# A change to a kernel

A Trainium2 kernel in Tile. Each change is traced through the code before it is run; then its result is given, and at the end why.

## The inputs

From the reference program:

~~~python
D_MODEL = 1024
BATCH = 1
SEQ = 256
DEPTH = 2
HEAD_DIM = 64
A_HEADS = 8
B_HEADS = 8
M_HEADS = 4
M_HEAD_DIM = 128
BRANCH_WIDTH = 512
N_BRANCH = 3
MOBA_BLOCK = 256
MOBA_TOPK = 3
IDX_HEADS = 8
IDX_DIM = 64
IDX_TOPK_MAX = 256
N_MEM = 256
ROPE_THETA = 500000.0
ROT_FRACTION = 4
Q_BLOCK = 128
RMS_EPS = 1e-6
IN_WIDTHS = (
    BRANCH_WIDTH, BRANCH_WIDTH, BRANCH_WIDTH, BRANCH_WIDTH,
    BRANCH_WIDTH, BRANCH_WIDTH, BRANCH_WIDTH, BRANCH_WIDTH,
    IDX_HEADS * IDX_DIM, IDX_DIM, IDX_HEADS,
    BRANCH_WIDTH, BRANCH_WIDTH,
    N_BRANCH * D_MODEL,
)
IN_COLS = sum(IN_WIDTHS)
GLA_HEADS = 4
GLA_WIDTH = GLA_HEADS * HEAD_DIM
GLA_GATE_RANK = 16
GLA_TAU = 16.0
GLA_CHUNK = 64
RWKV_HEADS = 4
RWKV_WIDTH = RWKV_HEADS * HEAD_DIM
RWKV_DECAY_RANK = 64
RWKV_ICLR_RANK = 64
RWKV_VRES_RANK = 32
RWKV_GATE_RANK = 160
RWKV_GN_EPS = 64e-5
NSA_HEADS = 8
NSA_KV_HEADS = 2
NSA_WIDTH = NSA_HEADS * HEAD_DIM
NSA_KV_WIDTH = NSA_KV_HEADS * HEAD_DIM
NSA_CMP_BLOCK = 32
def setup_inputs(seed=0):
    out = dict(first_inputs(seed))
    for name, value in second_inputs(seed + 1).items():
        if name != "x":
            out[name + "_2"] = value
    return out
def setup_inputs(seed=0):
    import zlib
    import numpy as np
    out = dict(_drawn_inputs(seed))
    spreads = {}
    factors = {'norm_g': 3.803,
     'mem_norm_g': 8.0,
     'final_g': 2.699,
     'gla_w_a2_2': 3.524,
     'gla_b_a_2': 8.0,
     'gla_ln_w_2': 7.358,
     'gla_ln_b_2': 8.0,
     'rwkv_mu_vres_2': 3.957,
     'rwkv_w2_2': 8.0,
     'rwkv_a0_2': 8.0,
     'rwkv_v0_2': 8.0,
     'rwkv_k_k_2': 40.163,
     'rwkv_k_a_2': 6.683,
     'rwkv_ln_w_2': 8.0,
     'rwkv_ln_b_2': 33.752,
     'nsa_pos_k_2': 64.0,
     'nsa_pos_v_2': 47.053}
    for name, (base, spread) in spreads.items():
        noise = np.random.default_rng([zlib.crc32(name.encode()), seed]).standard_normal(out[name].shape)
        drawn = base * np.exp(spread * noise) if base else spread * noise
        out[name] = jnp.asarray(drawn.astype(out[name].dtype))
    for name, factor in factors.items():
        out[name] = (out[name] * factor).astype(out[name].dtype)
    return out
~~~

## The kernel

This version passes the check below. Parts that the changes do not touch are left out, as marked.

~~~python
from contextlib import ExitStack, contextmanager
import numpy as np
import concourse.bass as bass
import concourse.tile as tile
from concourse import mybir
F32 = mybir.dt.float32
F32R = mybir.dt.float32r
BF16 = mybir.dt.bfloat16
AF = mybir.ActivationFunctionType
ALU = mybir.AluOpType
AX = mybir.AxisListType
PSUM = bass.MemoryType.PSUM
NEG = -1e30
S = 256
D = 1024
DEPTH = 2
FFN = 2816
W1 = [512] * 8 + [512, 64, 8, 512, 512, 3072]
O1 = np.concatenate([[0], np.cumsum(W1)]).tolist()
(A_Q, A_K, A_V, A_G, B_Q, B_K, B_V, B_G, I_Q, I_K, I_W, M_Q, M_G, MIX) = range(14)
def _lay(w):
    k, c = w.shape
    return w.reshape(k // 128, 128, c).transpose(1, 0, 2).reshape(128, -1)
def stream_plan():
    plan = []
    def proj(tag, get, k, cols):
        for u in range(0, k, 512):
            n = min(512, k - u)
            plan.append((f"{tag}.{u // 512}", n // 128 * cols,
                         lambda i, get=get, u=u, n=n: _lay(get(i)[u:u + n])))
    for l in range(DEPTH):
        def win(a, b, l=l):
            return lambda i: i["w_in"][l][:, a:b]
        for h, (a, b) in enumerate(((O1[I_W], O1[I_W + 1]), (O1[I_K], O1[I_K + 1]))):
            proj(f"iq{l}.{h}", lambda i, l=l, h=h, a=a, b=b: np.concatenate(
                [i["w_in"][l][:, O1[I_Q] + 256 * h:O1[I_Q] + 256 * h + 256], i["w_in"][l][:, a:b]], 1), D, 256 + b - a)
        for nm, s in (("bq", B_Q), ("bk", B_K), ("bv", B_V), ("bg", B_G), ("aq", A_Q), ("ak", A_K), ("av", A_V),
                      ("ag", A_G), ("mq", M_Q), ("mg", M_G)):
            proj(f"{nm}{l}", win(O1[s], O1[s] + 512), D, 512)
        proj(f"mk{l}", lambda i, l=l: i["w_mem_kv"][l][:, :512], D, 512)
        proj(f"mv{l}", lambda i, l=l: i["w_mem_kv"][l][:, 512:], D, 512)
        for g in range(2):
            for b in range(3):
                o = O1[MIX] + 1024 * b + 512 * g
                proj(f"mix{l}.{b}.{g}", win(o, o + 512), D, 512)
            for b in range(3):
                proj(f"br{l}.{b}.{g}", lambda i, l=l, b=b, g=g: i["w_branch"][l][b][:, 512 * g:512 * g + 512],
                     512, 512)
        for u in range(4):
            plan.append((f"wo{l}.{u}", 2048, lambda i, l=l, u=u: _lay(i["w_out"][l][256 * u:256 * u + 256])))
    gla, rw, nsa = 0, 1040, 2096
    for l in range(DEPTH):
        def cols(*rs, l=l):
            return lambda i: np.concatenate([i["w_in_2"][l][:, a:b] for a, b in rs], 1)
        def tail(i, l=l):
            w = i["w_in_2"][l]
            vres = i["w_in_vres_2"][l - 1] if l else np.zeros((D, 32), np.float32)
            return np.concatenate([w[:, rw + 1024:rw + 1056], vres, w[:, 1024:1040]], 1)
        proj(f"r1{l}", cols((rw, rw + 512)), D, 512)
        proj(f"r2{l}", cols((rw + 512, rw + 1024)), D, 512)
        proj(f"r3{l}", tail, D, 80)
        proj(f"g1{l}", cols((0, 512)), D, 512)
        proj(f"g2{l}", cols((512, 1024)), D, 512)
        qcols = [(nsa + 64 * h, nsa + 64 * h + 64) for h in HEADS]
        proj(f"n1{l}", cols(*qcols), D, 512)
        kv = lambda k: (nsa + 512 + 128 * k, nsa + 640 + 128 * k)
        proj(f"n2{l}", cols(kv(0), kv(2), kv(4), kv(1)), D, 512)
        def n3(i, l=l, kv=kv):
            w = i["w_in_2"][l]
            g = w[:, nsa + 1280:nsa + 1304].reshape(D, 8, 3)[:, HEADS].transpose(0, 2, 1).reshape(D, 24)
            return np.concatenate([w[:, slice(*kv(3))], w[:, slice(*kv(5))], g], 1)
        proj(f"n3{l}", n3, D, 280)
        for nm in ("k", "v"):
            for u in range(4):
                plan.append((f"c{nm}{l}.{u}", 1024,
                             lambda i, l=l, nm=nm, u=u: _lay(i[f"nsa_w{nm}1_2"][l][512 * u:512 * u + 512])))
        def wo(i, l=l):
            w = i["w_out_2"][l]
            return np.concatenate([w[:512]] + [w[512 + 64 * h:576 + 64 * h] for h in HEADS], 0)
        for u in range(4):
            plan.append((f"wo2{l}.{u}", 2048, lambda i, u=u, wo=wo: _lay(wo(i)[256 * u:256 * u + 256])))
        for j in range(11):
            proj(f"gu{l}.{j}", lambda i, l=l, j=j: np.concatenate(
                [i[n][l][:, 256 * j:256 * j + 256] for n in ("ffn_w_gate_2", "ffn_w_up_2")], 1), D, 512)
            plan.append((f"dn{l}.{j}", 2048, lambda i, l=l, j=j: _lay(i["ffn_w_down_2"][l][256 * j:256 * j + 256])))
    return plan
HEADS = [0, 4, 1, 5, 2, 6, 3, 7]
PLAN = stream_plan()
OFF = {}
_o = 0
for _n, _c, _f in PLAN:
    OFF[_n] = (_o, _c)
    _o += 128 * _c
STREAM = _o
def consts():
    c = {}
    pos = np.arange(S, dtype=np.float32)[:, None]
    inv = (np.float32(500000.0) ** (-np.arange(8, dtype=np.float32) / np.float32(8))).astype(np.float32)
    ang = pos * inv[None]
    cos, sin = np.cos(ang), np.sin(ang)
    r1 = np.concatenate([cos, cos, -sin, sin], 1)
    c["rope1"] = r1.reshape(2, 128, 32).transpose(1, 0, 2).reshape(128, 64)
    c["ident"] = np.eye(128)
    k = np.arange(128)
    half = 32
    inv = (np.float32(10000.0) ** (-np.arange(half, dtype=np.float32) / np.float32(half))).astype(np.float32)
    ang = pos * inv[None]
    cos, sin = np.cos(ang), np.sin(ang)
    r2 = np.concatenate([cos, cos, -sin, sin], 1)
    c["rope2"] = r2.reshape(2, 128, 128).transpose(1, 0, 2).reshape(128, 256)
    i, j = np.arange(128)[:, None], np.arange(128)[None, :]
    c["mstrict"] = np.concatenate([i < j, i <= j], 1)
    def lvl(m):
        return (i // (2 * m) == j // (2 * m)) & (i % (2 * m) >= m) & (j % (2 * m) < m)
    c["minv"] = np.concatenate([lvl(1) | (i == j)] + [lvl(m) for m in (2, 4, 8, 16, 32)], 1)
    c["mgla"] = np.concatenate([lvl(m).T for m in (1, 2, 4, 8, 16, 32, 64)], 1)
    c["ones64"] = i // 64 == j // 64
    cb = 16 * np.arange(15)[None] + 31
    ok = np.concatenate([(cb <= np.arange(128)[:, None] + 128 * t).astype(np.float32) for t in range(2)], 1)
    c["cmpok"] = ok
    c["cmpneg"] = np.where(ok > 0, 0.0, NEG)
    c["causal"] = np.where(k[None, :] <= k[:, None], 0.0, 1.0)
    return {n: np.ascontiguousarray(v.astype(np.float32)) for n, v in c.items()}
CONST = consts()
class Kern:
    def __init__(self, ctx, tc, ap):
        self.tc, self.nc, self.ap = tc, tc.nc, ap
        pool = lambda n, b, **k: ctx.enter_context(tc.tile_pool(name=n, bufs=b, **k))
        self.cp = pool("const", 1)
        self.wh = pool("whi", 4)
        self.wl = pool("wlo", 4)
        self.wr = pool("raw", 3)
        self.sm = pool("small", 4)
        self.pp, self.pr, self.pa, self.pg = (pool(n, b, space=PSUM) for n, b in (("pp", 2), ("pr", 2), ("pa", 3), ("pg", 1)))
        self.turn = 0
        nc = self.nc
        self.x = []
        for tt in range(2):
            t = self.cp.tile([128, D], F32, name=f"x{tt}")
            nc.sync.dma_start(t, ap["x"][0, 128 * tt:128 * tt + 128, :])
            self.x.append(t)
        self.c = {}
        self.load_consts(self.cp, ("ident", "rope1"))
        self.ident = self.c["ident"]
        self.identb = self.cp.tile([128, 128], BF16, name="identb")
        nc.vector.tensor_copy(self.identb, self.ident)
        self.negb = self.cp.tile([128, 128], BF16, name="negb")
        nc.vector.tensor_scalar(self.negb, self.ident, NEG, None, op0=ALU.mult)
        self.causb = self.cp.tile([128, 128], BF16, name="causb")
        self.load_cast("causal", self.causb)
        self.mhalf = self.cp.tile([128, 16], F32, name="mhalf")
        nc.vector.memset(self.mhalf, -0.5)
        self.one = self.cp.tile([128, 1], F32, name="one")
        nc.vector.memset(self.one, 1.0)
        self.ln10 = self.cp.tile([128, 1], F32, name="ln10")
        nc.vector.memset(self.ln10, float(10 * np.log(2.0)))
    def load_consts(self, pool, names):
        for n in names:
            t = pool.tile(list(CONST[n].shape), mybir.dt.from_np(CONST[n].dtype), name="c_" + n)
            self.nc.scalar.dma_start(t, self.ap["c_" + n])
            self.c[n] = t
    def load_cast(self, n, dst):
        w = CONST[n].shape[1]
        t = self.wr.tile([128, 1024], F32, name="raw")[:, :w]
        self.nc.scalar.dma_start(t, self.ap["c_" + n])
        self.nc.vector.tensor_copy(dst, t)
    @contextmanager
    def block(self, bufs):
        self.bufs = bufs
        with ExitStack() as ctx:
            pool = lambda n, b, **k: ctx.enter_context(self.tc.tile_pool(name=n, bufs=b, **k))
            self.act = pool("act", 1)
            yield
    def u(self, name, *shape, dt=F32):
        tag = TAGS.get(name, name)
        if tag in BUFS0:
            return self.cp.tile([128] + list(shape or (512,)), dt, name=name, tag=tag, bufs=BUFS0[tag])
        return self.act.tile([128] + list(shape or (512,)), dt, name=name, tag=tag, bufs=self.bufs.get(tag, 1))
    def c3(self, name):
        return self.u(name, 2, 256)
    def bank(self, pool, *shape):
        return pool.tile([128] + list(shape or (512,)), F32, name="ps", tag="ps")
    def ps(self, *shape):
        return self.bank(self.pa, *shape)
    def psg(self, *shape):
        return self.bank(self.pg, *shape)
    def psr(self, *shape):
        return self.bank(self.pr, *shape)
    def accs(self):
        return [[self.bank(p) for p in (self.pp, self.pr)] for tt in range(2)]
    def tt_(self, out, a, b, op):
        self.nc.vector.tensor_tensor(out=out, in0=a, in1=b, op=op)
    def stt(self, out, a, s, b, op0, op1, **k):
        self.nc.vector.scalar_tensor_tensor(out, a, s, b, op0=op0, op1=op1, **k)
    def unit(self, name, piece=1024, tag=None):
        nc = self.nc
        off, n = OFF[name]
        src = self.ap["stream"][off:off + 128 * n].rearrange("(p n) -> p n", p=128)
        parts = []
        piece = 512 if tag else piece
        for a in range(0, n, piece):
            b = min(n, a + piece)
            if tag:
                hi, lo = (self.act.tile([128, 512], F32R, name=w, tag=tag, bufs=self.bufs[tag]) for w in ("xhi", "xlo"))
            else:
                hi, lo = self.wh.tile([128, 1024], F32R, name="whi"), self.wl.tile([128, 1024], F32R, name="wlo")
            raw = self.wr.tile([128, 1024], F32, name="raw")[:, :b - a]
            nc.sync.dma_start(raw, src[:, a:b])
            nc.scalar.copy(hi[:, :b - a], raw)
            self.tt_(lo[:, :b - a], raw, hi[:, :b - a].bitcast(F32), ALU.subtract)
            parts.append((hi, lo))
        def cols(a, n):
            h, l = parts[a // piece]
            a %= piece
            return h[:, a:a + n], l[:, a:a + n]
        return cols
    def mm3(self, out, a, b, start, stop):
        mm = self.nc.tensor.matmul
        mm(out, a[0], b[0], start=start, stop=False)
        mm(out, a[0], b[1], start=False, stop=False)
        mm(out, a[1], b[0], start=False, stop=stop)
    def next_pool(self):
        self.turn ^= 1
        return (self.pr, self.pp)[self.turn]
    def proj_tok(self, xT, tag, cols, done, pool, skew=False, then=None, hold=()):
        args = [(tag, cols, done, pool)] + ([then] if then else [])
        ps, ws = [], []
        for i, (tag, cols, _, pool) in enumerate(args):
            ps.append([self.bank(p) for p in (pool if isinstance(pool, tuple) else (pool, pool))])
            ws.append([self.unit(f"{tag}.{u}", 1024 // cols * cols, hold[u] if i and u < len(hold) else None) for u in range(2)])
        order = [(0, kc, tt) for kc in range(8) for tt in range(2)]
        m = 4 * len(hold)
        if skew:
            order = [(i, kc, tt) for tt in range(2) for i in range(len(args)) for kc in range(m if i else 8)]
        order += [(1, kc, tt) for kc in range(m, 8) for tt in range(2) if then]
        for i, kc, tt in order:
            _, cols, done, _ = args[i]
            self.mm3(ps[i][tt][:, :cols], xT.tok(kc, tt), ws[i][kc // 4](kc % 4 * cols, cols), kc == 0, kc == 7)
            if kc == 7:
                done(tt, ps[i][tt])
    def proj_feat(self, tag, xT, done, pool, kch=8):
        ps = [self.bank(p, 2, 256) for p in (pool if isinstance(pool, tuple) else (pool, pool))]
        ws = [self.unit(f"{tag}.{u}") for u in range(kch // 4)]
        for kc in range(kch):
            for c in range(4):
                self.mm3(ps[c // 2][:, c % 2, :], ws[kc // 4](kc % 4 * 512 + 128 * c, 128), xT.both(kc),
                         kc == 0 and c % 2 == 0, kc == kch - 1 and c % 2 == 1)
        for p in range(2):
            done(p, ps[p])
    def out_proj(self, tags, parts, ps, ws, first=0, n=None, skew=0):
        n = n or len(tags)
        def go(i, w, tt):
            h, lo = parts[i]
            sl = slice(128 * tt, 128 * tt + 128)
            for kk in range(2):
                for cg in range(2):
                    self.mm3(ps[tt][cg], (h[:, kk, sl], lo[:, kk, sl]), w(1024 * kk + 512 * cg, 512),
                             first + i + kk == 0, first + i == n - 1 and kk == 1)
        w = [ws[i] if i in ws else self.unit(t) for i, t in enumerate(tags)]
        m = len(tags) - skew
        order = [(i, tt) for i in range(m) for tt in range(2)] + [(i, tt) for tt in range(2) for i in range(m, len(tags))]
        for i, tt in order:
            go(i, w[i], tt)
    def split(self, src, h, l, scale=1.0):
        nc = self.nc
        if scale == 1.0:
            nc.scalar.copy(h, src)
            self.tt_(l, src, h.bitcast(F32), ALU.subtract)
        else:
            nc.scalar.activation(h, src, AF.Copy, scale=scale)
            self.stt(l, src, scale, h.bitcast(F32), ALU.mult, ALU.subtract)
    def transposed(self, ps, srcs):
        pt = ps(4, 128)
        for j, s in enumerate(srcs):
            self.nc.tensor.transpose(pt[:, j], s, self.ident)
        return pt[:, :len(srcs)]
    def transp(self, src, dst, tt):
        pt = self.transposed(self.psg, [src[:, 128 * j:128 * j + 128] for j in range(4)])
        self.nc.scalar.copy(dst[:, :, 128 * tt:128 * tt + 128], pt)
    def bcast(self, ap_row):
        t = [self.u("row") for cg in range(2)]
        for cg in range(2):
            self.nc.scalar.dma_start(t[cg], ap_row[512 * cg:512 * cg + 512].partition_broadcast(128))
        return t
    def rms(self, xs, g, xT, ps=None, out=None):
        nc = self.nc
        for tt in range(2):
            x = xs[tt]
            ss = self.sm.tile([128, 2], F32, name="ss")
            o = out[tt] if out is not None else self.u("xn", D)
            for cg in range(2):
                cs = slice(512 * cg, 512 * cg + 512)
                if ps is not None:
                    self.tt_(x[:, cs], ps[tt][cg], x[:, cs], ALU.add)
                nc.scalar.activation(xT.h[cg][:, :, 128 * tt:128 * tt + 128], x[:, cs].rearrange("p (c s) -> p c s", c=4), AF.Square,
                                     accum_out=ss[:, cg:cg + 1])
            ms = self.sm.tile([128, 2], F32, name="ms")
            self.tt_(ms[:, 0:1], ss[:, 0:1], ss[:, 1:2], ALU.add)
            nc.vector.tensor_scalar(ms[:, 1:2], ms[:, 0:1], 1.0 / D, 1e-6, op0=ALU.mult, op1=ALU.add)
            rs = self.sm.tile([128, 1], F32, name="rs")
            nc.gpsimd.tensor_tensor(out=rs, in0=ms[:, 1:2], in1=self.mhalf[:, 0:1], op=ALU.pow)
            for cg in range(2):
                cs = slice(512 * cg, 512 * cg + 512)
                self.stt(o[:, cs], x[:, cs], rs, g[cg], ALU.mult, ALU.mult)
                if xT is not None:
                    xT.put(o[:, cs], cg, tt)
    def deep_norm(self, x, ps, w, b, xT=None, out=None):
        nc = self.nc
        for tt in range(2):
            t = [self.u("dn") for cg in range(2)]
            st = self.sm.tile([128, 2, 6], F32, name="dn_s")
            for cg in range(2):
                cs = slice(512 * cg, 512 * cg + 512)
                self.stt(t[cg], x[tt][:, cs], ALPHA, ps[tt][cg], ALU.mult, ALU.add)
                nc.vector.bn_stats(out=st[:, cg], in_=t[cg])
            mv = self.sm.tile([128, 4], F32, name="dn_m")
            nc.vector.bn_aggr(out=mv[:, 0:2], in_=st.rearrange("p a b -> p (a b)"))
            nc.vector.tensor_scalar(mv[:, 2:3], mv[:, 1:2], 1e-5, None, op0=ALU.add)
            nc.gpsimd.tensor_tensor(out=mv[:, 3:4], in0=mv[:, 2:3], in1=self.mhalf[:, 0:1], op=ALU.pow)
            for cg in range(2):
                self.stt(t[cg], t[cg], mv[:, 0:1], w[cg], ALU.subtract, ALU.mult)
            for cg in range(2):
                cs = slice(512 * cg, 512 * cg + 512)
                self.stt(x[tt][:, cs], t[cg], mv[:, 3:4], b[cg], ALU.mult, ALU.add)
                if xT is not None:
                    xT.put(x[tt][:, cs], cg, tt)
                if out is not None:
                    nc.sync.dma_start(out[0, 128 * tt:128 * tt + 128, cs], x[tt][:, cs])
    def rope1(self, tt, ps, nh, dst):
        tab = self.c["rope1"][:, 32 * tt:32 * tt + 32]
        p3 = ps[:, :64 * nh].rearrange("p (h d) -> p h d", d=64)
        d3 = dst.rearrange("p (h d) -> p h d", d=64)
        self.nc.scalar.copy(d3[:, :, 16:], p3[:, :, 16:])
        t1 = self.u("ro1", 8, 16)[:, :nh]
        t2 = self.u("ro2", 8, 16)[:, :nh]
        bc = lambda a, n: tab[:, None, a:a + n].to_broadcast([128, nh, n])
        self.tt_(t1, p3[:, :, :16], bc(0, 16), ALU.mult)
        self.tt_(t2[:, :, 0:8], p3[:, :, 8:16], bc(16, 8), ALU.mult)
        self.tt_(t2[:, :, 8:16], p3[:, :, 0:8], bc(24, 8), ALU.mult)
        self.tt_(d3[:, :, :16], t1, t2, ALU.add)
    def rope_proj(self, tag, hT, name, skew=False):
        dst = self.u(name, 4, 256)
        def done(tt, ps):
            q = self.u("rq")
            self.rope1(tt, ps, 8, q)
            self.transp(q, dst, tt)
        self.proj_tok(hT, tag, 512, done, self.next_pool(), skew)
        return dst
    def tok_proj(self, wtag, xT, name, done=None):
        dst = [self.u(name) for tt in range(2)]
        def d(tt, ps):
            if done is None:
                self.nc.scalar.copy(dst[tt], ps)
            else:
                done(dst[tt], ps)
        self.proj_tok(xT, wtag, 512, d, self.next_pool())
        return dst
    def silu2(self, dst, ps):
        t = self.u("tg")
        self.nc.scalar.activation(t, ps, AF.Tanh, scale=0.5)
        self.stt(dst, t, 1.0, ps, ALU.add, ALU.mult)
    def softmax_pv(self, sv, heads, nk, scale, vt, o, ocol, den, first, last):
        nc = self.nc
        nh = len(heads)
        mx = self.sm.tile([128, 4], F32, name="mx")
        nc.vector.tensor_reduce(out=mx[:, :nh], in_=sv, axis=AX.X, op=ALU.max)
        nb = self.sm.tile([128, 4], F32, name="nb")
# ... lines 368 to 401 left out
    def gate_out(self, o, den, g2, nh, ysT, tt):
        rd = self.sm.tile([128, 8], F32, name="rd")
        self.nc.vector.reciprocal(rd[:, :nh], den[:, :nh])
        y = self.u("yb")
        d = 512 // nh
        self.tt_(y.rearrange("p (h d) -> p h d", h=nh), o.rearrange("p (h d) -> p h d", h=nh),
                 rd[:, :nh, None].to_broadcast([128, nh, d]), ALU.mult)
        self.tt_(y, y, g2, ALU.mult)
        ysT.put(y, 0, tt, 0.5)
    def index_mask(self, iqT, ikT, wi, tt):
# ... lines 412 to 439 left out
        m8 = self.sm.tile([128, 8], F32, name="m8")
# ... lines 441 to 457 left out
        def proj():
            mk = self.u("mk", 4, 256)
            self.proj_feat(f"mk{l}", mT, lambda p, ps: nc.scalar.copy(mk[:, 2 * p:2 * p + 2, :], ps), self.next_pool())
            return mk, self.tok_proj(f"mv{l}", mT, "mv")
        return proj
    def attend(self, qT, kT, v, g2, ysT, masks):
        for tt in range(2):
            o = self.ps()
            den = self.sm.tile([128, 8], F32, name="den")
            self.causal_attn(qT[:, :, 128 * tt:128 * tt + 128], lambda pr, h, n: kT[pr, h // 2, :n], lambda k, h: v[k][:, 64 * h:64 * h + 64],
                             tt, o, den, masks and masks[tt])
            self.gate_out(o, den, g2[tt], 8, ysT, tt)
    def attend_mem(self, mq, mk, mv, g2, ysT):
        for tt in range(2):
            o = self.ps()
            den = self.sm.tile([128, 8], F32, name="den")
            for hp in range(2):
                s3 = self.ps(2, 256)
                for i in range(2):
                    h = 2 * hp + i
                    self.nc.tensor.matmul(s3[:, i], mq[:, h, 128 * tt:128 * tt + 128], mk[:, h, :], start=i == 0, stop=i == 1)
                self.softmax_pv(s3, [2 * hp, 2 * hp + 1], 2, 128 ** -0.5, lambda k, h: mv[k][:, 128 * h:128 * h + 128],
                                o, lambda h: slice(128 * h, 128 * h + 128), den, hp == 0, hp == 1)
            self.gate_out(o, den, g2[tt], 4, ysT, tt)
    def block1_layer(self, l, hT, mem):
# ... lines 483 to 485 left out
        ikT = self.act.tile([128, 256], F32, name="ikT")
        wi = [self.sm.tile([128, 8], F32, name="wi") for tt in range(2)]
# ... lines 488 to 506 left out
        def branch(n, masks):
            qT = self.rope_proj(f"{n}q{l}", hT, "qT")
            kT = self.rope_proj(f"{n}k{l}", hT, "kT")
            v = self.tok_proj(f"{n}v{l}", hT, "v")
            g2 = self.tok_proj(f"{n}g{l}", hT, "g", self.silu2)
            y = Feat(self, 4, "ys")
            self.attend(qT, kT, v, g2, y, masks)
            return y
# ... lines 515 to 530 left out
                def up(p, ps, gi=gi, b=b):
                    t = gts[gi][p]
                    self.stt(t, t, 1.0, ps, ALU.add, ALU.mult)
                    i = 2 * gi + p
                    if b:
                        self.tt_(acc[i], acc[i], t, ALU.add)
                    else:
                        acc[i] = t
# ... lines 539 to 547 left out
    def shifted(self, ps, mu, nu, out, np_=128):
        for c, o in enumerate(out):
            p = ps[:np_, c]
            self.nc.scalar.activation(o, p, AF.Copy, scale=nu[:, c:c + 1])
            self.stt(o[:, 1:256], p[:, 0:255], mu[:, c:c + 1], o[:, 1:256], ALU.mult, ALU.add)
    def rwkv_inputs(self, l, xT, P, hp):
        R = {n: self.c3("r_" + n) for n in "rkv"}
        wg = self.c3("r_wg")
        wa, g0 = wg[:, 0], wg[:, 1]
        tl = self.act.tile([128, 256], F32, name="r_tail")
        outs = {(1, 0): R["r"], (1, 1): R["k"], (2, 0): R["v"], (2, 1): wg}
        def done(g):
            def f(p, ps):
                m = 4 * (g - 1) + 2 * p
                self.shifted(ps, P[:, P_MU + m:P_MU + m + 2], hp[:, 10 + m:12 + m], [outs[g, p][:, 0], outs[g, p][:, 1]])
            return f
# ... lines 564 to 571 left out
    def low_rank(self, psum, P, off, r0, r1, rhs):
        ps = psum(2, 256)
        for c in range(2):
            self.nc.tensor.matmul(ps[:, c], P[r0:r1, off + 128 * c:off + 128 * c + 128], rhs[r0:r1], start=c == 0, stop=c == 1)
        return ps
    def tanh_half(self, ps, hb):
        t = self.c3("th")
        for c in range(2):
            self.nc.scalar.activation(t[:, c], ps[:, c], AF.Tanh, bias=hb[:, c:c + 1], scale=0.5)
        return t
    def head_norm(self, o, eps, wb, name):
        nc = self.nc
        h8 = lambda a: a.rearrange("p t (h d) -> p (t h) d", d=64)
        sm = self.sm.tile([128, 4, 8], F32, name="hn")
# ... lines 586 to 599 left out
    def rwkv(self, l, R, wa, g0, tl, P, hp, rows, out):
# ... lines 601 to 613 left out
        ref = self.sm.tile([128, 2, 2], F32, name="r_ref")
# ... lines 615 to 624 left out
        G = self.sm.tile([128, 2], F32, name="r_G")
# ... lines 626 to 650 left out
        AR = [self.c3("r_AR") for _ in range(2)]
# ... lines 652 to 673 left out
        bs = self.sm.tile([128, 8], F32, name="r_bs")
# ... lines 675 to 681 left out
        def products(tt, nm, st):
            for j in range(2):
                pr = slice(64 * j, 64 * j + 64)
                ps = self.psr(2, 2, 128)
                for c in range(2):
                    mm(ps[:, c], st[pr, c, 128 * tt:128 * tt + 128], ar4[tt][pr, :, c, :], start=c == 0, stop=c == 1)
                m = self.u("r_M", 2, 2, 128)
                self.tt_(m, ps, mst, ALU.mult)
                M[tt][nm, j] = m
# ... lines 691 to 713 left out
        for q in range(1, 6):
            X = []
# ... lines 716 to 751 left out
        for tt in both:
            n = 64 * (tt + 1)
            WU = self.u("r_WU", 4, 128)
# ... lines 755 to 767 left out
        tiles = [(TM[tt], M[tt], WUs[tt], V[tt]) for tt in both]
# ... lines 769 to 779 left out
        Z = self.act.tile([128, 2, 2, 64], F32, name="r_Z")
# ... lines 781 to 796 left out
        for tt in range(2):
            tm, M, WU, V = tiles[tt]
            if tt:
# ... lines 800 to 803 left out
                RW = self.u("r_RW", 2, 128)
# ... lines 805 to 812 left out
            self.tt_(y[:, tt], yp.rearrange("p h d -> p (h d)"), yv[:, tt], ALU.add)
        yn = self.head_norm(y, 64e-5, rows[1], "r_yn")
        self.tt_(yn, yn, out, ALU.add)
        self.tt_(out, yn, g2, ALU.mult)
    def out_feat(self, ys, scale):
        h, lo = self.u("oh", 2, 256, dt=F32R), self.u("ol", 2, 256, dt=F32R)
        for tt in range(2):
            pt = self.transposed(self.ps, [ys[tt][:, 128 * c:128 * c + 128] for c in range(2)])
            sl = slice(128 * tt, 128 * tt + 128)
            self.split(pt, h[:, :, sl], lo[:, :, sl], scale)
        return h, lo
# ... lines 824 to 826 left out
        def done(p, ps):
            if p == 0:
                nc.scalar.mul(q, ps, 0.125)
            else:
                nc.scalar.copy(k, ps)
        self.proj_feat(f"g1{l}", xT, done, self.pp)
        v, g2 = self.c3("g_v"), self.c3("g_g")
        def done2(tt, ps):
            nc.scalar.copy(v[:, tt], ps[:, 0:256])
            nc.scalar.activation(g2[:, tt], ps[:, 256:512], AF.Tanh, scale=0.5)
            self.stt(g2[:, tt], g2[:, tt], 1.0, ps[:, 256:512], ALU.add, ALU.mult)
# ... lines 838 to 854 left out
    def gla(self, ins, b, rows, out):
# ... lines 856 to 859 left out
        ST = [self.u("g_S", 2, 2, 128) for j in range(2)]
# ... lines 861 to 870 left out
        for lv in range(8):
# ... lines 872 to 875 left out
            E = self.c3("g_E")
# ... lines 877 to 898 left out
        for h in range(4):
# ... lines 900 to 903 left out
            mm(o[:, 1, hs], off[:, j, c], v[:, 0, hs], start=False, stop=h == 3)
        yn = self.head_norm(o, 1e-5, rows[0], "g_yn")
        self.tt_(out, yn, g2, ALU.mult)
    def rope2(self, tt, ps, nh, dst):
        tab = self.c["rope2"][:, 128 * tt:128 * tt + 128]
        p3 = ps[:, :64 * nh].rearrange("p (h d) -> p h d", d=64)
        d3 = dst[:, :64 * nh].rearrange("p (h d) -> p h d", d=64)
        t = self.u("ro")
        t3 = t[:, :64 * nh].rearrange("p (h d) -> p h d", d=64)
        bc = lambda a, n: tab[:, None, a:a + n].to_broadcast([128, nh, n])
        self.tt_(d3, p3, bc(0, 64), ALU.mult)
        self.tt_(t3[:, :, 0:32], p3[:, :, 32:64], bc(64, 32), ALU.mult)
        self.tt_(t3[:, :, 32:64], p3[:, :, 0:32], bc(96, 32), ALU.mult)
        self.tt_(d3, d3, t3, ALU.add)
    def nsa_inputs(self, l, xT):
        nc = self.nc
        kT = {n: self.act.tile([128, 256], F32, name=f"n_k{n}") for n in "sw"}
        KX = {n: self.act.tile([128, 2, 128], F32, name=f"n_x{n}") for n in "kv"}
        vt = {n: [self.act.tile([128, 128], F32, name=f"n_v{n}{tt}") for tt in range(2)] for n in "sw"}
        gc = [self.sm.tile([128, 24], F32, name="n_gc") for tt in range(2)]
# ... lines 924 to 940 left out
        def vdone(tt, ps):
            for i, n in enumerate("sw"):
                nc.scalar.copy(vt[n][tt], ps[:, 128 * i:128 * i + 128])
            nc.scalar.activation(gc[tt], ps[:, 256:280], AF.Tanh, scale=0.5)
            nc.vector.tensor_scalar(gc[tt], gc[tt], 1.0, 0.5, op0=ALU.add, op1=ALU.mult)
        qT = [self.u("n_qT", 4, 128) for tt in range(2)]
        def qdone(tt, ps):
            t = self.u("n_q")
            self.rope2(tt, ps, 8, t)
            nc.scalar.copy(qT[tt], self.transposed(self.ps, [t[:, 128 * j:128 * j + 128] for j in range(4)]))
# ... lines 951 to 953 left out
    def nsa_compress(self, l, KX, P):
# ... lines 955 to 957 left out
        for n, po in (("k", P_POSK), ("v", P_POSV)):
            X = self.u("n_X", 16, 2, 15)
# ... lines 960 to 962 left out
            X = X.rearrange("p c g b -> p c (g b)")
# ... lines 964 to 979 left out
            hd = self.act.tile([128, 2, 2, 16], F32, name=f"n_hid{n}")
# ... lines 981 to 984 left out
        kc = self.act.tile([128, 2, 15], F32, name="n_kc")
# ... lines 986 to 993 left out
        nc.gpsimd.memset(hv, 0.0)
        for j in range(4):
            nc.gpsimd.tensor_copy(hv[:, :, :, j, 0:16], hid["v"])
        ps = self.ps(2, 64)
        for g in range(2):
            for hc in range(2):
                mm(ps[:, g], hv[:, hc, g], P[:, P_W2V + 128 * hc:P_W2V + 128 * hc + 64], start=g + hc == 0, stop=g + hc == 2)
        vc = []
        for g in range(2):
            bd = self.act.tile([128, 4, 64], F32, name=f"n_vc{g}")
            nc.gpsimd.memset(bd, 0.0)
            for j in range(4):
                pr = slice(32 * j, 32 * j + 32)
                nc.scalar.mul(bd[pr, j], ps[pr, g], 0.5)
            vc.append(bd)
        return kc, vc
    def nsa_direct(self, qT, kT, vt, gc, out):
        nc = self.nc
        h3 = lambda a: a.rearrange("p (h d) -> p h d", d=64)
        for tt in range(2):
            acc = out[tt]
            den = self.sm.tile([128, 2, 8], F32, name="n_den")
            cf = self.sm.tile([128, 2, 8], F32, name="n_cf")
            gate = gc[tt].rearrange("p (b h) -> p b h", b=3)
            for i, n in enumerate("sw"):
                o = self.ps()
                self.causal_attn(qT[tt], lambda pr, h, m: kT[n][pr, :m], lambda k, h: vt[n][k][:, 64 * (h % 2):64 * (h % 2) + 64],
                                 tt, o, den[:, i])
                nc.vector.reciprocal(cf[:, i], den[:, i])
                self.tt_(cf[:, i], cf[:, i], gate[:, 1 + i], ALU.mult)
                t = acc if i == 0 else self.u("n_t")
                self.tt_(h3(t), h3(o), cf[:, i, :, None].to_broadcast([128, 8, 64]), ALU.mult)
                if i:
                    self.tt_(acc, acc, t, ALU.add)
    def nsa_compressed(self, qT, gc, kc, vc, out):
        nc = self.nc
        mm = nc.tensor.matmul
        cst = self.c
        for tt in range(2):
            acc = out[tt]
            den = self.sm.tile([128, 8], F32, name="n_cden")
            cf = self.sm.tile([128, 8], F32, name="n_ccf")
            gate = gc[tt].rearrange("p (b h) -> p b h", b=3)
            ps = self.ps(4, 2, 15)
            for j in range(4):
                mm(ps[:, j], qT[tt][:, j], kc, start=j == 0, stop=j == 3)
            s = self.u("n_s", 8, 15)
            ok = lambda nm: cst[nm][:, None, 15 * tt:15 * tt + 15]
            self.tt_(s, ps.rearrange("p j g b -> p (j g) b"), ok("cmpneg").to_broadcast([128, 8, 15]), ALU.add)
            mx = self.sm.tile([128, 8], F32, name="n_mx")
            nc.vector.tensor_reduce(out=mx, in_=s, axis=AX.X, op=ALU.max)
            self.tt_(s, s, mx[:, :, None].to_broadcast([128, 8, 15]), ALU.subtract)
            nc.scalar.activation(s, s, AF.Exp, scale=0.125)
            nc.vector.tensor_reduce(out=den, in_=s, axis=AX.X, op=ALU.add)
            nc.vector.reciprocal(cf, den)
            self.tt_(cf, cf, gate[:, 0], ALU.mult)
            pc = self.u("n_pc", 2, 4, 32)
            nc.gpsimd.memset(pc, 0.0)
            for g in range(2):
                self.tt_(pc[:, g, :, 0:15], s.rearrange("p (j g) b -> p g j b", g=2)[:, g], ok("cmpok").to_broadcast([128, 4, 15]), ALU.mult)
            pt = self.transposed(self.ps, [pc[:, g].rearrange("p j b -> p (j b)") for g in range(2)])
            pT = self.u("n_pT", 2, 128)
            nc.scalar.copy(pT, pt)
            oc = self.ps(2, 4, 64)
            for g in range(2):
                mm(oc[:, g], pT[:, g], vc[g], start=g == 0, stop=g == 1)
            t = self.u("n_t", 4, 2, 64)
            c3 = cf.rearrange("p (j g) -> p g j", g=2)
            for g in range(2):
                self.tt_(t[:, :, g], oc[:, g], c3[:, g, :, None].to_broadcast([128, 4, 64]), ALU.mult)
            self.tt_(acc, acc, t.rearrange("p j g d -> p (j g d)"), ALU.add)
    def block2_layer(self, l, xT):
        nc = self.nc
        P = self.act.tile([128, P_N], F32, name="P2")
        nc.scalar.dma_start(P, self.ap["p2"][l])
        rows = []
        for n in range(2):
            rows.append(self.c3("rows2"))
            nc.scalar.dma_start(rows[n], self.ap["rows2"][l, 512 * n:512 * n + 512].partition_broadcast(128))
        hp = self.sm.tile([128, 19], F32, name="hp2")
        nc.gpsimd.tensor_scalar(hp[:, 10:19], P[:, P_MU:P_MU + 9], -1.0, 1.0, op0=ALU.mult, op1=ALU.add)
        nc.gpsimd.tensor_scalar(hp[:, 0:6], P[:, P_W0:P_W0 + 6], 0.5, None, op0=ALU.mult)
        nc.gpsimd.tensor_scalar(hp[:, 6:8], P[:, P_KA:P_KA + 2], 0.5, None, op0=ALU.mult)
        nc.gpsimd.tensor_scalar(hp[:, 8:10], hp[:, 6:8], -1.0, 1.0, op0=ALU.mult, op1=ALU.add)
        yr, yg = self.c3("yr"), self.c3("yg")
        yn = [self.u("yn") for tt in range(2)]
        qT, kT, KX, vt, gc = self.nsa_inputs(l, xT)
        R, wa, g0, tl = self.rwkv_inputs(l, xT, P, hp)
        rwkv = self.rwkv(l, R, wa, g0, tl, P, hp, rows, yr)
        next(rwkv)
        self.nsa_direct(qT, kT, vt, gc, yn)
        gi = self.gla_inputs(l, xT)
        kc, vc = self.nsa_compress(l, KX, P)
        self.nsa_compressed(qT, gc, kc, vc, yn)
        held = {1: self.unit(f"wo2{l}.2", tag="A")}
        next(rwkv, None)
        held[0] = self.unit(f"wo2{l}.1")
        held[2] = self.unit(f"wo2{l}.3", tag="R")
        b = self.gla_decay(tl, P)
        self.gla(gi, b, rows, yg)
        ps = self.accs()
        parts = [self.out_feat([yr[:, 0], yr[:, 1]], 0.5), self.out_feat([yn[0][:, 0:256], yn[1][:, 0:256]], 1.0),
                 self.out_feat([yn[0][:, 256:512], yn[1][:, 256:512]], 1.0), self.out_feat([yg[:, 0], yg[:, 1]], 0.5)]
        self.out_proj([f"wo2{l}.{u}" for u in (1, 2, 3, 0)], parts, ps, held, skew=3)
        return ps
    def ffn(self, l, xT):
        nc = self.nc
        ps = self.accs()
        pools = ((self.pa, self.pa), (self.pa, self.pg))
        def act(gate, up):
            t = self.c3("f_t")
            nc.scalar.activation(t, gate, AF.Tanh, scale=0.5)
            self.stt(t, t, 1.0, gate, ALU.add, ALU.mult)
            self.tt_(t, t, up, ALU.mult)
            return t
        def feat(j):
            h, lo = self.u("f_h", 2, 256, dt=F32R), self.u("f_l", 2, 256, dt=F32R)
            pts = []
            def done(p, pt):
                pts.append(pt)
                if p:
                    self.split(act(*pts), h, lo, 0.5)
            self.proj_feat(f"gu{l}.{j}", xT, done, pools[j % 2])
            return h, lo
        def tok(*js):
            outs = [(self.u("f_h", 2, 256, dt=F32R), self.u("f_l", 2, 256, dt=F32R)) for j in js]
            def done(o):
                def f(tt, pt):
                    t = self.u("f_t")[:, :256]
                    nc.scalar.activation(t, pt[:, :256], AF.Tanh, scale=0.5)
                    self.stt(t, t, 1.0, pt[:, :256], ALU.add, ALU.mult)
                    self.tt_(t, t, pt[:, 256:], ALU.mult)
                    pt = self.transposed(self.ps, [t[:, 128 * c:128 * c + 128] for c in range(2)])
                    sl = slice(128 * tt, 128 * tt + 128)
                    self.split(pt, o[0][:, :, sl], o[1][:, :, sl], 0.5)
                return f
            a, b = [(f"gu{l}.{j}", 512, done(o), pool) for j, o, pool in zip(js, outs, pools)]
            self.proj_tok(xT, *a, True, b, ("R",))
            return outs
        parts = dict(enumerate(tok(0, 1)))
        for j in range(2, 11):
            if j == 9:
                held = [self.unit(f"dn{l}.{k}", tag="R") for k in (8, 9)]
            parts[j] = feat(j)
            if j < 9:
                self.out_proj([f"dn{l}.{j - 2}"], [parts.pop(j - 2)], ps, {}, j - 2, 11)
        js = sorted(parts)
        self.out_proj([f"dn{l}.{j}" for j in js], [parts[j] for j in js], ps, dict(enumerate(held, 1)), js[0], 11, 3)
        return ps
    def run(self, out, stop=None):
        nc = self.nc
        x = self.x
        with self.block(BUFS1):
            mem = self.mem_kv(0)
            ps = None
            for l in range(DEPTH):
                hT = Feat(self, 8, "hT")
                self.rms(x, self.bcast(self.ap["norm_g"][l]), hT, ps)
                ps = self.block1_layer(l, hT, mem)
                if l + 1 < DEPTH:
                    mem = self.mem_kv(l + 1)
        with self.block(BUFS2):
            self.load_consts(self.act, [n for n in CONST if n not in self.c and n not in ("minv", "mgla", "causal")])
            for n, dt in (("minv", BF16), ("mgla", mybir.dt.uint8)):
                self.c[n] = self.act.tile(list(CONST[n].shape), dt, name="c_" + n)
                self.load_cast(n, self.c[n])
            self.minv = self.c["minv"]
            self.vfirst = self.act.tile([128, 2, 256], F32, name="vfirst")
            xT = Feat(self, 8, "xT")
            self.rms(x, self.bcast(self.ap["final_g"]), xT, ps, x)
            if stop == "b1":
                for tt in range(2):
                    nc.sync.dma_start(out[0, 128 * tt:128 * tt + 128, :], x[tt])
                return
            for l in range(DEPTH):
                ln = [self.bcast(self.ap[n + "_2"][l]) for n in ("ln1_w", "ln1_b")]
                ps = self.block2_layer(l, xT)
                xT = Feat(self, 8, "xT")
                self.deep_norm(x, ps, *ln, xT)
                ln = [self.bcast(self.ap[n + "_2"][l]) for n in ("ln2_w", "ln2_b")]
                ps = self.ffn(l, xT)
                last = l == DEPTH - 1
                xT = None if last else Feat(self, 8, "xT")
                self.deep_norm(x, ps, *ln, xT, out if last else None)
class Feat:
    def __init__(self, kern, n, name):
        self.k = kern
        self.h = [kern.u(name + "h", 4, 256, dt=F32R) for _ in range(n // 4)]
        self.l = [kern.u(name + "l", 4, 256, dt=F32R) for _ in range(n // 4)]
    def put(self, src, g, tt, scale=1.0):
        pt = self.k.transposed(self.k.ps, [src[:, 128 * j:128 * j + 128] for j in range(4)])
        sl = slice(128 * tt, 128 * tt + 128)
        self.k.split(pt, self.h[g][:, :, sl], self.l[g][:, :, sl], scale)
    def tok(self, kc, tt):
        sl = slice(128 * tt, 128 * tt + 128)
        return self.h[kc // 4][:, kc % 4, sl], self.l[kc // 4][:, kc % 4, sl]
    def both(self, kc):
        return self.h[kc // 4][:, kc % 4], self.l[kc // 4][:, kc % 4]
BUFS0 = dict(xT=4, row=4)
BUFS1 = dict(ys=6, xn=3, qk=5, mv=2, vg=10, rq=3, tg=2, A=9, ro1=4, ro2=4, iacc=2, iwork=2, imask=2, ik2=2)
BUFS2 = dict(R=22, A=10, L=6, G=6, yn=2, rows2=2, n_pc=2, n_s=2)
TAGS = {n: t for t, names in {
    "ys": "ysh ysl mTh mTl", "xn": "mem xn", "qk": "iqT qT kT mqT", "vg": "v g gt",
    "A": "pexp ptsb yb irel mh ml n_X n_Xh n_Xl n_x2 n_hv n_t n_pT ro n_k n_dup n_q",
    "L": "g_z g_az g_b g_S g_off g_E g_yn g_ynx g_ynq dn",
    "xT": "xTh xTl hTh hTl", "G": "g_q g_k g_v g_g n_qT",
    "R": "r_r r_k r_v r_wg th ld cs ep en vd kk2 ssg kn r_AR r_B ke r_K r_tm r_M r_P r_Q r_X r_rhs r_yv r_WU r_co r_kt "
         "r_g2 r_y r_RW r_yn r_ynx r_ynq dsh f_h f_l f_t oh ol",
}.items() for n in names.split()}
ALPHA = float((2 * DEPTH) ** 0.25)
SMALL = ["x", "mem", "norm_g", "mem_norm_g", "final_g", "ln1_w_2", "ln1_b_2", "ln2_w_2", "ln2_b_2"]
P_MU, P_W0, P_A0, P_V0, P_KK, P_KA, P_BA, P_RK, P_POSK, P_POSV, P_W2K, P_W2V, P_WA, P_G2, P_TAIL = (
    0, 9, 11, 13, 15, 17, 19, 21, 25, 41, 57, 313, 569, 825, 1081)
P_N = 1337
def params2(i, l):
    p = np.zeros((128, P_N), np.float32)
    def put(o, v):
        p[:, o:o + v.size // 128] = v.reshape(-1, 128).T
    mu = i["rwkv_mu_2"][l]
    put(P_MU, mu[:1024])
    p[0:32, P_MU + 8] = mu[1024:1056]
    if l:
        p[32:64, P_MU + 8] = i["rwkv_mu_vres_2"][l - 1]
        put(P_V0, i["rwkv_v0_2"][l - 1])
        p[32:64, P_TAIL:P_TAIL + 256] = i["rwkv_v2_2"][l - 1]
    put(P_W0, i["rwkv_w0_2"][l])
    put(P_A0, i["rwkv_a0_2"][l])
    put(P_KK, i["rwkv_k_k_2"][l])
    put(P_KA, i["rwkv_k_a_2"][l])
    put(P_BA, i["gla_b_a_2"][l])
    rk = i["rwkv_r_k_2"][l]
    for c in range(2):
        for j in range(2):
            p[64 * j:64 * j + 64, P_RK + 2 * c + j] = rk[2 * c + j]
    for o, n in ((P_POSK, "k"), (P_POSV, "v")):
        put(o, i[f"nsa_pos_{n}_2"][l])
    for o, n in ((P_W2K, "k"), (P_W2V, "v")):
        w = i[f"nsa_w{n}2_2"][l]
        p[:, o:o + 256] = _lay(np.concatenate([w, w], 1))
    p[0:64, P_WA:P_WA + 256] = i["rwkv_w2_2"][l]
    p[64:128, P_WA:P_WA + 256] = i["rwkv_a2_2"][l]
    p[:, P_G2:P_G2 + 256] = i["rwkv_g2_2"][l][:128]
    p[0:32, P_TAIL:P_TAIL + 256] = i["rwkv_g2_2"][l][128:]
    p[64:80, P_TAIL:P_TAIL + 256] = i["gla_w_a2_2"][l]
    return p
def host_arrays(inputs):
    i = {k: np.asarray(v) for k, v in inputs.items()}
    arrays = {"stream": np.concatenate([np.ascontiguousarray(f(i)).reshape(-1) for _, _, f in PLAN])}
    arrays["p2"] = np.stack([params2(i, l) for l in range(DEPTH)])
    arrays["rows2"] = np.stack([np.concatenate([i[n][l] for n in ("gla_ln_w_2", "gla_ln_b_2", "rwkv_ln_w_2",
                                                                  "rwkv_ln_b_2")]) for l in range(DEPTH)])
    for n in SMALL:
        arrays[n] = np.ascontiguousarray(i[n])
    for n, v in CONST.items():
        arrays["c_" + n] = v
    return arrays
def build(nc, arrays, stop=None):
    ap = {n: nc.dram_tensor(f"in_{n}_dram", a.shape, mybir.dt.from_np(a.dtype), kind="ExternalInput").ap()
          for n, a in arrays.items()}
    out = nc.dram_tensor("out_0_dram", (1, S, D), F32, kind="ExternalOutput").ap()
    with tile.TileContext(nc) as tc:
        with ExitStack() as ctx:
            Kern(ctx, tc, ap).run(out, stop)
def kernel(**inputs):
    import concourse.bacc as _bacc
    from concourse.bass_utils import run_bass_kernel_spmd as _run
    nc = _bacc.Bacc("TRN2", target_bir_lowering=False, num_devices=1)
    arrays = host_arrays(inputs)
    build(nc, arrays)
    r = _run(nc, [{f"in_{n}_dram": a for n, a in arrays.items()}], core_ids=[0])
    return r.results[0]["out_0_dram"]
~~~

## The check

Each version is built for the chip and then run in the instruction-level simulator with its race detector on. The run must end, and the outputs must be finite and agree with the reference within bounds. A version can fail by a data race, a semaphore race, a deadlock, NaN or inf, wrong values, a read of memory that it has not written, or a refusal by the build. The simulator fills memory that was never written with NaN and refuses most reads of bytes that still belong to an earlier tile. Tile gives a tile its slot at its first write; tiles of one tag take their slots in the order in which the code first writes them, while other ready work may be reordered; a deadlock over slots is found when the kernel is built. The race detector takes semaphore waits and drains, with what follows from them, as order. Queue order serves between TensorE's matmuls and transposes, except in the row-tile case below; on another engine it does not order a compute instruction's write after an earlier compute instruction's read, whatever the distance. It also counts as data races, when nothing orders them, two engines on one PSUM bank and 32-partition quadrant, reads included; two matmuls from different row tiles of one tiling mode into one bank and quadrant; and two Pool instructions in which different Q7 cores both read or both write the same 16 partitions, the cores being counted from each operand's start partition. A wait on an engine's compute instruction covers its earlier compute instructions. Most reads of SBUF or PSUM bytes last written under another tensor's name are refused, padding included.

## Change 1, to the kernel above

~~~diff
--- before.py
+++ after.py
@@ -128,8 +128,8 @@
         pool = lambda n, b, **k: ctx.enter_context(tc.tile_pool(name=n, bufs=b, **k))
         self.cp = pool("const", 1)
         self.wh = pool("whi", 4)
-        self.wl = pool("wlo", 4)
-        self.wr = pool("raw", 3)
+        self.wl = pool("wlo", 3)
+        self.wr = pool("raw", 4)
         self.sm = pool("small", 4)
         self.pp, self.pr, self.pa, self.pg = (pool(n, b, space=PSUM) for n, b in (("pp", 2), ("pr", 2), ("pa", 3), ("pg", 1)))
         self.turn = 0
~~~

### Trace

1. The diff has one hunk.
 - `pool("wlo", 4)` becomes 3: tiles named `wlo`, [128, 1024] F32R, written by the subtraction in `unit` and read by matmuls.
 - `pool("raw", 3)` becomes 4: tiles named `raw`, [128, 1024] F32, written by DMA and read by the scalar copy and the subtraction, and also used by `load_cast`.
 - `whi` stays at 4. No PSUM pool, index or shape changes.

2. Space. A `wlo` tile is 1024 × 4 = 4096 bytes per partition, and so is a `raw` tile. The sum moves by −4096 + 4096 = 0, so no space refusal arises.

3. `raw` with 4 slots. The writer is `nc.sync.dma_start(raw, src[:, a:b])`. The readers are `nc.scalar.copy(hi...)` and `self.tt_(lo..., raw, ...)`. If a `lo` waits for its slot, its raw stays live. Does that hold anything else? Up to three later raws can still load, one more pending piece than before. The slot alone creates no new wait.

4. `wlo` in plain projections. With cols = 512 a unit has n = 4·512 = 2048 columns and piece = 1024, so two pieces, and two units give lo0..lo3. In the non-skew order (kc, tt), lo0 serves kc 0 and 1 for both tt. Those matmuls precede any need for lo3 and need only lo0. lo0 frees after kc 1, then lo3 (kc 6, 7) is written. This closes; `proj_feat` also has kc outermost, so it closes the same way.

5. `out_proj` with skew=3. In `ffn`, js = 7..10 and `held` supplies indices 1 and 2 in tag R. Only dn.7 (lo0, lo1) and dn.10 (lo2, lo3) use `wlo`. m = 1, so both tt of item 0 run first and lo0 frees before lo3 is needed. In `block2_layer`, held[0] is wo2.1 and the late unit is wo2.0; item 0 again runs both tt first. Closed.

6. Skewed `proj_tok` in `ffn.tok`: `self.proj_tok(xT, *a, True, b, ("R",))`. For a (gu.0), hold applies only when i is nonzero, so both units take `wlo`: lo0 kc 0-1, lo1 kc 2-3, lo2 kc 4-5, lo3 kc 6-7. For b, unit 0 is in tag R and unit 1 adds lo4, lo5. m = 4, and the order becomes:
 - tt 0: a kc 0..7, b kc 0..3
 - tt 1: a kc 0..7, b kc 0..3
 - then b kc 4..7 for both tt.
 So lo0's last readers are the a matmuls at tt 1, kc 0 and 1.

7. With three slots, lo0, lo1, lo2 fill them. lo3's write needs lo0 released, since first writes of the tag run in code order and lo0, lo1, lo2 all have readers at tt 1. Could the tt 1 matmuls simply be scheduled early? They need hi0, lo0 and xT, all ready, and their own bank ps[0][1]. That bank's first write must be checked.

8. Banks: `pools = ((self.pa, self.pa), (self.pa, self.pg))`; a has ps00 and ps01, both in `pa`, tag "ps", and b has ps10 in `pa` and ps11 in `pg`. At kc == 7 of tt 0, `done(tt, ps[i][tt])` runs inline and calls `self.transposed(self.ps, ...)`, whose `pt` is also `pa`, tag "ps". Code order of first writes in that tag: ps00 (tt 0 kc 0), pt (after tt 0 kc 7), ps10 (b tt 0 kc 0), ps01 (a tt 1 kc 0).

9. Following the waits:
 - ps01's first write comes after pt's first write, by tag order.
 - pt's transposes read t, made from ps00 after kc 7 of tt 0.
 - kc 6 and 7 of tt 0 read lo3.
 - lo3's write needs the release of lo0, lo1 or lo2.
 - Each such release needs an a matmul at tt 1, which writes ps01.
 The chain returns to its start. It depends on no left-out line and no timing.

10. Did four slots avoid it? Then lo0..lo3 are all resident, ps00 completes, `done` runs, pt is written, ps01 follows, and the tt 1 matmuls release lo0 and lo1 for lo4 and lo5, needed only in the final b kc 4..7. `whi` keeps 4, so only the lo half closes the cycle.

11. Remaining places. `unit(..., tag=...)` pieces live in `self.act` and are unaffected. Other skewed callers may sit in the left-out lines of block 1; nothing is assumed about them. Operands and engines are unchanged, so legality and written-bytes questions do not arise anew.

12. Weighing: space is neutral and the raw change is harmless. The slot cycle in `ffn.tok` between `wlo` and the `pa` banks is certain on every schedule that keeps first writes in tag order, and it is met at build time, before any values exist. The forecast is a deadlock over slots found by the build.

Verdict before the run: it deadlocks (chance of passing: 4 in 100).

### Result

The version deadlocked.

~~~text
DeadlockException: Deadlock detected!
Tile whi_9364 (needed by I-9368, InstTensorCopy from kernel.py::209) is waiting for a slot of tag 'whi' (without tag= or offset=, a tile's tag is its name) of pool 'whi' (bufs=4); all of that tag's slots are held by whi_9314, whi_9320, whi_9326, whi_9332.
Tile wlo_9333 (needed by I-9337, InstTensorTensor from kernel.py::192) is waiting for a slot of tag 'wlo' (without tag= or offset=, a tile's tag is its name) of pool 'wlo' (bufs=3); all of that tag's slots are held by wlo_9315, wlo_9321, wlo_9327.
Tile row_11160 (needed by I-11162, InstDMACopy from kernel.py::283) is waiting for a slot of tag 'row' (without tag= or offset=, a tile's tag is its name) of pool 'const' (bufs=4); all of that tag's slots are held by row_9296, row_9297, row_9300, row_9301.
Tile raw_9520 (needed by I-9521, InstDMACopy from kernel.py::208) is waiting for a slot of tag 'raw' (without tag= or offset=, a tile's tag is its name) of pool 'raw' (bufs=4); all of that tag's slots are held by raw_9334, raw_9366, raw_9372, raw_9514.
If the tiles on a line above must be live at the same time, raise bufs= for their tag or give some of them another tag.
  line 1262, in kernel: build(nc, arrays)
  line 1254, in build: with tile.TileContext(nc) as tc:
~~~

## Trying a fix

Step 9 found it: wlo_9333 is lo3, and wlo_9315, wlo_9321, wlo_9327 are lo0 to lo2, holding all three slots of `pool("wlo", 3)`. whi_9364, behind four held `whi`, follows. The repair must release lo0 before lo3 is needed, keeping both new counts.

~~~diff
--- before.py
+++ after.py
@@ -1129,5 +1129,5 @@
                 return f
             a, b = [(f"gu{l}.{j}", 512, done(o), pool) for j, o, pool in zip(js, outs, pools)]
-            self.proj_tok(xT, *a, True, b, ("R",))
+            self.proj_tok(xT, *a, False, b)
             return outs
         parts = dict(enumerate(tok(0, 1)))
~~~

Without skew, both tt of a run kc by kc, so lo0 frees after kc 1 and lo3 can follow. With `hold` empty, m is 0 and b covers kc 0 to 7, its eight pieces cut to four ordinary ones. In `pa`, ps00 and ps01 come before any transpose, leaving a third slot. Space is unchanged and tag R carries less. The main risk is a later slot cycle in `ffn` or layer 1, though the printed orders there close. Chance of passing: 88 in 100.

The patched version passed the check.

The run confirms that `skew` False and an empty `hold` together remove the cycle with `wlo` at 3 and `raw` at 4; the patched version was not run on a chip. It cures the fault and gives up both the skewed order in `ffn.tok` and the holding of b's first unit in tag R. In the forecast, "its eight pieces" is wrong: four held pieces plus two ordinary ones made six, now four.

## Why change 1 failed

The check's rule decides it: tiles of one tag are first written in code order, so a tile whose first write waits, here pt in `pa` for its data, also holds back every later first write of its tag. Before the change, four `wlo` slots held all of gu.0's pieces, so tt 0 could reach kc 7 and `done` before any piece had to be released.

On a chip. The build stops while the instructions are being ordered, so no program exists and nothing reaches a chip.

The trace in hindsight. Steps 6 to 9 decided it: step 6 found the order in which tt 1 reads a's pieces again, step 7 that lo0, lo1 and lo2 all have readers there, and steps 8 and 9 tied the tt 1 bank in `pa` to `done`, hence to kc 7 and the fourth piece. Step 3's count of three later raws also fits: `raw_9334` is held beside `raw_9366`, `raw_9372` and `raw_9514`. Step 11 left open skewed callers in left-out block 1 lines; the pass of the patched version, which changes only the call in `ffn.tok`, shows that no other printed or left-out place deadlocks with three `wlo` slots. The PSUM link of step 9 rests on printed code and the stated order rule, since the message lists no `ps` tile.

To carry over. When a weight pool loses a slot, count for each skewed loop the pieces that the first token half needs and that the second half reads again. If they exceed `bufs`, check whether the second half's PSUM bank must wait for the first half to finish.
